# A change to a kernel

A Trainium2 kernel in Tile for eight cores. Each change is traced through the code before it is run; then its result is given, and at the end why.

## The inputs

From the reference program:

~~~python
D_MODEL = 1024
BATCH = 1
SEQ = 128
DEPTH = 2
DEC_BATCH = 1
DEC_SEQ = 512
PAST_LEN = 128
GRID_W = 64
N_HEADS = 8
N_KV = 2
HEAD_DIM = 64
GROUP = N_HEADS // N_KV
ATT_W = N_HEADS * HEAD_DIM
KV_W = N_KV * HEAD_DIM
WINDOW = 128
BLOCK = 128
ROPE_BASE = 10000.0
CONV_W = D_MODEL // 4
CONV_K = 31
POOL_W = D_MODEL // 4
POOL_SIZES = (2, 4, 8, 16)
N_POOL_G = 4
POOL_G = POOL_W // N_POOL_G
SC_W = D_MODEL // 4
SC_K = 3
N_BRANCH = 4
D_FF = 4 * D_MODEL
EPS = 1e-6
NEG = -1e30
SPLIT_SIZES = (CONV_W, CONV_W, POOL_W, SC_W, SC_W, SC_W, ATT_W, KV_W, KV_W, N_BRANCH * D_MODEL)
IN_W = 2 * CONV_W + POOL_W + 3 * SC_W + ATT_W + 2 * KV_W + N_BRANCH * D_MODEL
kernel_name = "hybrid_diffusion_parallel_mixer_step"
_drawn_inputs = setup_float32
def setup_float32(seed: int = 0) -> dict:
    key = jax.random.key(0)
    ks = jax.random.split(key, 32)
    f32 = jnp.float32
    def nrm(i, shape, scale=1.0):
        return jax.random.normal(ks[i], shape, f32) * scale
    L = DEPTH
    return {
        'x_prompt': nrm(0, (BATCH, SEQ, D_MODEL)),
        'x_sample': nrm(1, (DEC_BATCH, DEC_SEQ, D_MODEL)),
        'cache_k': nrm(2, (DEC_BATCH, DEPTH, PAST_LEN, N_KV, HEAD_DIM)),
        'cache_v': nrm(3, (DEC_BATCH, DEPTH, PAST_LEN, N_KV, HEAD_DIM)),
        'c': nrm(4, (DEC_BATCH, D_MODEL)),
        'c_ctx': nrm(5, (D_MODEL,)),
        'w_ada': nrm(6, (L, D_MODEL, 6 * D_MODEL), 0.5 * D_MODEL ** -0.5),
        'b_ada': nrm(7, (L, 6 * D_MODEL), 0.02),
        'g_pre_mix': 1.0 + nrm(8, (L, D_MODEL), 0.05),
        'g_post_mix': 1.0 + nrm(9, (L, D_MODEL), 0.05),
        'g_pre_ffn': 1.0 + nrm(10, (L, D_MODEL), 0.05),
        'g_post_ffn': 1.0 + nrm(11, (L, D_MODEL), 0.05),
        'w_in': nrm(12, (L, D_MODEL, IN_W), D_MODEL ** -0.5),
        'w_conv_a': nrm(13, (L, CONV_K, CONV_W), CONV_K ** -0.5),
        'b_conv_a': nrm(14, (L, CONV_W), 0.02),
        'ln_g_a': 1.0 + nrm(15, (L, CONV_W), 0.05),
        'ln_b_a': nrm(16, (L, CONV_W), 0.02),
        'w_a_out': nrm(17, (L, CONV_W, D_MODEL), CONV_W ** -0.5),
        'w_pool': nrm(18, (L, N_POOL_G, POOL_G, POOL_G), POOL_G ** -0.5),
        'pool_scale': 1.0 + nrm(19, (L, POOL_W), 0.1),
        'w_b_out': nrm(20, (L, POOL_W, D_MODEL), POOL_W ** -0.5),
        'w_sc': nrm(21, (L, SC_K, SC_W), SC_K ** -0.5),
        'w_c_out': nrm(22, (L, SC_W, D_MODEL), SC_W ** -0.5),
        'sink': nrm(23, (L, N_HEADS), 0.5),
        'w_d_out': nrm(24, (L, ATT_W, D_MODEL), ATT_W ** -0.5),
        'w_o': nrm(25, (L, D_MODEL, D_MODEL), D_MODEL ** -0.5),
        'w_ff1': nrm(26, (L, D_MODEL, D_FF), D_MODEL ** -0.5),
        'w_ff2': nrm(27, (L, D_FF, D_MODEL), D_FF ** -0.5),
    }
def setup_float32(seed=0):
    import zlib
    import numpy as np
    out = dict(_drawn_inputs(seed))
    spreads = {}
    factors = {'cache_k': 5.216,
     'cache_v': 4.347,
     'g_post_ffn': 3.008,
     'b_conv_a': 8.0,
     'ln_g_a': 18.434,
     'ln_b_a': 45.789,
     'sink': 53.39,
     'g_post_mix': 2.72,
     'pool_scale': 7.659}
    for name, (base, spread) in spreads.items():
        noise = np.random.default_rng([zlib.crc32(name.encode()), seed]).standard_normal(out[name].shape)
        drawn = base * np.exp(spread * noise) if base else spread * noise
        out[name] = __import__('jax').numpy.asarray(drawn.astype(out[name].dtype))
    for name, factor in factors.items():
        out[name] = (out[name] * factor).astype(out[name].dtype)
    return out
def setup_inputs():
    return {k: jnp.asarray(v).astype(jnp.bfloat16) for k, v in setup_float32(0).items()}
~~~

## The kernel

This version passes the check below. Parts that the changes do not touch are left out, as marked.

~~~python
import numpy as np
import ml_dtypes
import concourse.bass as bass
from concourse import mybir
BF = mybir.dt.bfloat16
F32 = mybir.dt.float32
I32 = mybir.dt.int32
ALU = mybir.AluOpType
ACTF = mybir.ActivationFunctionType
AX = mybir.AxisListType
G8 = [list(range(8))]
EPS = 1e-6
L = 2
C8 = ("core_a", "core_b", "hbm")
def input_shard_spec():
    return {
        "x_prompt": (None, C8, None),
        "x_sample": (None, C8, None),
        "c": (None, C8),
        "c_ctx": (C8,),
        "w_ada": (None, C8, None),
        "sink": (None, C8),
        "w_ff1": (None, None, C8),
        "w_ff2": (None, C8, None),
    }
# ... lines 26 to 52 left out
    corr = np.zeros((8, 32, 16), f)
# ... lines 54 to 67 left out
CH = {"X": (0, 40, ((0, 40, 0),)), "Y": (40, 80, ((40, 64, 0), (64, 80, 1)))}
US, PS_, ZS = 544, 528, 514
def kernel(tc, ins, outs):
# ... lines 71 to 73 left out
    t_taps = nc.inline_tensor(taps_np, name="t_taps")
    t_corr = nc.inline_tensor(corr_np, name="t_corr")
    pid = nc.partition_id()
    V, A, PE, PL, SP = nc.vector, nc.scalar, nc.tensor, nc.gpsimd, nc.sync
    SEQ = {"S": (512, 64), "P": (128, 16)}
    TO = {"S": 0, "P": 64}
    import contextlib
    es = contextlib.ExitStack()
    with es:
        cst = es.enter_context(tc.sbuf_pool(name="cst", bufs=1))
# ... lines 84 to 86 left out
        sm = es.enter_context(tc.sbuf_pool(name="sm", bufs=1))
        psum = es.enter_context(tc.psum_pool(name="psum", bufs=8))
        def ps(dt=F32):
            return psum.tile([128, 512 if dt == F32 else 1024], dt, tag="ps", name="ps")
        paced = []
        group = {"dep": None, "on": False}
        def ld(out, in_, pace=True, q=None):
            inst = (q or SP).dma_start(out=out, in_=in_)
            if group.get("after") is not None:
                sync_dep(inst.ins, group.pop("after"))
            if pace:
                dep = group["dep"] if group["on"] else (paced[-2] if len(paced) >= 2 else None)
                if dep is not None:
                    sync_dep(inst.ins, dep)
                if group["on"]:
                    group["last"] = inst.ins
                else:
                    paced.append(inst.ins)
        def sync_dep(inst, dep):
            tc.add_manual_dep(inst, dep.name, mybir.DependencyInfo(
                mybir.DependencyClass.Sync, mybir.DependencyReason.DATA), reason="pace loads")
        @contextlib.contextmanager
        def one_load():
            group["dep"] = paced[-2] if len(paced) >= 2 else None
            group["on"] = True
            yield
            group["on"] = False
            paced.append(group["last"])
        x_tok = cst.tile([80, 1024], BF, name="x_tok")
        cond = cst.tile([128, 2], BF, name="cond")
        MC = cst.tile([128, 128 * 4 + 32 + 1024], BF, name="MC")
        rows1 = cst.tile([128, 128], BF, name="rows1")
        rows2 = cst.tile([128, 128], BF, name="rows2")
        V.memset(rows2[:], 0.0)
        I = MC[:, 0:128]
        ROT = MC[:, 128:256]
        MPREV = MC[:, 256:384]
        MNEXT = MC[:, 384:512]
        E4 = MC[:, 512:544]
        COS = MC[:, 544:1056]
        SIN = MC[:, 1056:1568]
        ada = {}
        def load_ada(l, ch, pace=True):
            w = wp2.tile([128, 2048], BF, tag="ada", name="ada")
            ld(w[:], ins["w_ada"][l, :, ch * 2048:(ch + 1) * 2048], pace)
            ada[l, ch] = w
        ld(cond[:, 0:1], ins["c"][0].rearrange("(p o) -> p o", o=1), False)
        ld(x_tok[0:64, :], ins["x_sample"][0], False, A)
        ld(cond[:, 1:2], ins["c_ctx"].rearrange("(p o) -> p o", o=1), False)
        load_ada(0, 0, False)
        ld(MC[:, 0:128], t_main[:, 0:128], False, A)
        ld(x_tok[64:80, :], ins["x_prompt"][0], False, A)
# ... lines 139 to 142 left out
        def load_win(l, part, pace=True, after=None):
            wv = ins["w_in"][l].rearrange("(k p) n -> p k n", p=128)
            if part == 0:
                WT = wp1.tile([128, 8, 384], BF, tag="wt", name="wt")
                W_in[l] = [WT, None]
                for off, slot in ((0, 0), (1024, 32)):
                    for h in range(2):
                        ld(WT[:, :, slot + 16 * h:slot + 16 * h + 16], wv[:, :, bass.ds(off + 128 * h + pid * 16, 16)], pace)
                ld(WT[:, :, 64:128], wv[:, :, bass.ds(2176 + (pid // 4) * 64, 64)], pace)
                for off, slot in ((256, 128), (1280, 160), (768, 192), (512, 224)):
                    for h in range(2):
                        ld(WT[:, :, slot + 16 * h:slot + 16 * h + 16], wv[:, :, bass.ds(off + 128 * h + pid * 16, 16)], pace)
                ld(WT[:, :, 256:320], wv[:, :, bass.ds(1536 + pid * 64, 64)], pace)
                ld(WT[:, :, 320:384], wv[:, :, bass.ds(2048 + (pid // 4) * 64, 64)], pace)
            else:
                WG = wp1.tile([128, 8, 512], BF, tag="wg", name="wg")
                W_in[l][1] = WG
                for hh in range(2):
                    if after is not None:
                        group["after"] = after
                    ld(WG[:, :, 256 * hh:256 * hh + 256], wv[:, :, bass.ds(2304 + 256 * hh + pid * 512, 256)], pace)
        load_win(0, 0, False)
        tapsT = cst.tile([128, 4], F32, name="tapsT")
        sinkb = cst.tile([128, L], BF, name="sinkb")
        corr = cst.tile([64, 16], F32, name="corr")
        kcl = {l: (cst.tile([128, 64], BF, name=f"kc{l}"), cst.tile([128, 64], BF, name=f"vc{l}")) for l in range(L)}
        def small_loads():
            for gi, gn in enumerate(("g_pre_ffn", "g_post_ffn")):
                ld(rows2[16 * gi:16 * gi + 16, :], ins[gn].rearrange("l (j p) -> (l j) p", p=128), False, A)
            for gi, gn in enumerate(("ln_g_a", "ln_b_a", "pool_scale")):
                ld(rows2[52 + 4 * gi:56 + 4 * gi, :], ins[gn].rearrange("l (j p) -> (l j) p", p=128), False, A)
            for l in range(L):
                for j in range(4):
                    ni = 8 if j < 3 else 7
                    ld(rows2[32 + 8 * l:32 + 8 * l + ni, 32 * j:32 * j + 32].rearrange("i (h c) -> i h c", h=2),
                       ins["w_conv_a"][l, j:31:4, :].rearrange("i (h c) -> i h c", h=2)[:, :, bass.ds(pid * 16, 16)], False, A)
                ld(rows2[48 + l:49 + l, 0:96].rearrange("o (k h c) -> o k h c", k=3, h=2),
                   ins["w_sc"][l:l + 1].rearrange("o k (h c) -> o k h c", h=2)[:, :, :, bass.ds(pid * 16, 16)], False, A)
                ld(rows2[50 + l:51 + l, 0:32].rearrange("o (h c) -> o h c", h=2),
                   ins["b_conv_a"][l:l + 1].rearrange("o (h c) -> o h c", h=2)[:, :, bass.ds(pid * 16, 16)], False, A)
            ld(tapsT[:], t_taps[bass.ds(pid, 1)].rearrange("o p i -> (o p) i"), False)
            ld(corr[32:64, :], t_corr[bass.ds(pid, 1)].rearrange("o p i -> (o p) i"), False)
            ld(sinkb[:], ins["sink"].rearrange("l o -> o l").broadcast_to([128, L]), False)
            for l in range(L):
                for t, nm in ((kcl[l][0], "cache_k"), (kcl[l][1], "cache_v")):
                    ld(t[:], ins[nm][0, l].rearrange("t k d -> t (k d)")[:, bass.ds((pid // 4) * 64, 64)], False)
        WO = {}
        def load_out(l):
            wb = wp1.tile([128, 2, 1024], BF, tag="wb", name="wb")
            ld(wb[:], ins["w_b_out"][l].rearrange("(h p) n -> p h n", p=128))
            bd = []
            for h in range(2):
                t = wp1.tile([128, 128], BF, tag=f"bd{h}", name=f"bd{h}")
                V.memset(t[:], 0.0)
                for a in range(2):
                    ld(t[64 * a:64 * a + 64, 64 * a:64 * a + 64], ins["w_pool"][l, 2 * h + a])
                bd.append(t)
            wc = wp1.tile([128, 2, 1024], BF, tag="wc", name="wc")
            ld(wc[:], ins["w_c_out"][l].rearrange("(h p) n -> p h n", p=128))
            wa = wp1.tile([128, 2, 1024], BF, tag="wa", name="wa")
            ld(wa[:], ins["w_a_out"][l].rearrange("(h p) n -> p h n", p=128))
            wd = wp1.tile([128, 4, 1024], BF, tag="wd", name="wd")
            with one_load():
              for R in range(8):
                ld(wd[16 * R:16 * R + 16, :, :], ins["w_d_out"][l, 64 * R:64 * R + 64, :].rearrange("(u c) n -> c u n", c=16))
            wo = wp1.tile([128, 8, 1024], BF, tag="wo", name="wo")
            for hh in range(4):
                ld(wo[:, 2 * hh:2 * hh + 2, :], ins["w_o"][l, 256 * hh:256 * hh + 256].rearrange("(h p) n -> p h n", p=128))
            WO[l] = dict(wc=wc, wb=wb, bd=bd, wd=wd, wa=wa, wo=wo)
        WF = {}
        def load_ff(l):
            f1 = wp1.tile([128, 8, 512], BF, tag="f1", name="f1")
            for hh in range(2):
                ld(f1[:, 4 * hh:4 * hh + 4, :], ins["w_ff1"][l, 512 * hh:512 * hh + 512].rearrange("(k p) n -> p k n", p=128))
            f2 = wp1.tile([128, 4, 1024], BF, tag="f2", name="f2")
            for hh in range(2):
                ld(f2[:, 2 * hh:2 * hh + 2, :], ins["w_ff2"][l, 256 * hh:256 * hh + 256].rearrange("(k p) n -> p k n", p=128))
            WF[l] = (f1, f2)
        ones = cst.tile([128, 128], BF, name="ones")
        V.memset(ones[:], 1.0 / 1024)
        ones256 = cst.tile([128, 128], BF, name="ones256")
        V.memset(ones256[:], 1.0 / 256)
        epst = {}
        for m in (2, 8, 32):
            hi = float(np.float32(ml_dtypes.bfloat16(m * EPS)))
            t = cst.tile([128, 2, 80], BF, name=f"eps{m}")
# ... lines 229 to 231 left out
        def add_eps(ps_ap, w, m, on):
            for i in range(2):
                PE.matmul(ps_ap, on[:], epst[m][:, i, 0:w], start=False, stop=(i == 1))
        th = sm.tile([128, 2], F32, tag="th", name="th")
        A.activation(th[:], cond[:], ACTF.Tanh, scale=0.5)
        ch_ = sm.tile([128, 2], F32, tag="ch", name="ch")
        V.tensor_scalar(ch_[:], cond[:], 0.5, None, ALU.mult)
        cs = cst.tile([128, 2], BF, name="cs")
        V.scalar_tensor_tensor(cs[:], th[:], 1.0, ch_[:], ALU.add, ALU.mult)
        def bcast(out_ap, in_ap, pattern, kind, stream=None, sizes=None):
            with tc.collective(replica_groups=G8, shared_outs=[out_ap], sems=1, stream=stream) as cc:
                inc = cc.remote_dma_broadcast_einops(out_ap, in_ap, remote_sem=cc.sems[0], sizes=sizes, **{kind: pattern})
                cc.wait_inc(cc.sems[0], inc, acquire=[out_ap])
        MOD = {l: cst.tile([128, 48, 2], F32, name=f"mod{l}") for l in range(L)}
        MD = {}
        state = {}
        def mods(l, lo, hi):
            w = 32 * (hi - lo)
            pm = ps()
            for ch in range(lo, hi):
                for j in range(16):
                    o = 32 * (ch - lo) + 2 * j
                    PE.matmul(pm[:, o:o + 2], ada[l, ch][:, 128 * j:128 * j + 128], cs[:], start=True, stop=True)
            snd = sm.tile([128, w], F32, tag="msnd", name="msnd")
            V.tensor_copy(snd[:], pm[:, 0:w])
            rcv = sm.tile([128, 8, w], F32, tag="mrcv", name="mrcv")
            bcast(rcv[:], snd[:], "R p f -> S p R f", "repeat")
            state[l, lo] = rcv
        def mods_fin(l, lo, hi):
            rcv = state[l, lo]
            nj = 16 * (hi - lo)
            m = MOD[l][:, 16 * lo:16 * hi, :]
            V.tensor_reduce(m.rearrange("p j c -> p (j c)"), rcv[:].rearrange("p r f -> p f r"), AX.X, ALU.add)
            V.tensor_tensor(m, m, state["col1"][:, 48 * l + 16 * lo:48 * l + 16 * hi].unsqueeze(2).broadcast_to([128, nj, 2]), ALU.add)
            def g(gi):
                c = state["col1"][:, 96 + 16 * gi + 8 * l:104 + 16 * gi + 8 * l] if gi < 2 else \
                    state["col2"][:, 16 * gi - 32 + 8 * l:16 * gi - 24 + 8 * l]
                return c.unsqueeze(2).broadcast_to([128, 8, 2])
            M = MOD[l]
            for which in range(lo, hi):
                if which == 0:
                    a1 = cst.tile([128, 8, 2], F32, name=f"a1_{l}")
                    V.scalar_tensor_tensor(a1[:], M[:, 8:16, :], 1.0, g(0), ALU.add, ALU.mult)
                    MD[l, "A1"] = a1
                    MD[l, "B1"] = M[:, 0:8, :]
                elif which == 1:
                    g1 = cst.tile([128, 8, 2], F32, name=f"g1_{l}")
                    V.tensor_tensor(g1[:], M[:, 16:24, :], g(1), ALU.mult)
                    MD[l, "G1"] = g1
                    MD[l, "B2"] = M[:, 24:32, :]
                else:
                    a2 = cst.tile([128, 8, 2], F32, name=f"a2_{l}")
                    V.scalar_tensor_tensor(a2[:], M[:, 32:40, :], 1.0, g(2), ALU.add, ALU.mult)
                    MD[l, "A2"] = a2
                    g2 = cst.tile([128, 8, 2], F32, name=f"g2_{l}")
                    V.tensor_tensor(g2[:], M[:, 40:48, :], g(3), ALU.mult)
                    MD[l, "G2"] = g2
        mods(0, 0, 1)
        def rsqrt(v, w, tag, out_dt=BF):
            yi = sm.tile([128, w], I32, tag="ryi" + tag, name="ryi")
            V.tensor_scalar(yi[:], v.bitcast(I32), -0.5, 1597463007.0, ALU.mult, ALU.add)
            y = yi[:].bitcast(F32)
            ya = sm.tile([128, w], F32, tag="rya" + tag, name="rya")
            ro_ = sm.tile([128, w], out_dt, tag="rout" + tag, name="rout")
            for it in range(2):
                V.scalar_tensor_tensor(ya[:], v, -0.5, y, ALU.mult, ALU.mult)
                V.tensor_tensor(ya[:], ya[:], y, ALU.mult)
                V.scalar_tensor_tensor(ro_[:] if it == 1 else y, ya[:], 1.5, y, ALU.add, ALU.mult)
            return ro_
        def bck(ap2d, w):
            return ap2d.unsqueeze(1).broadcast_to([128, 8, w])
        def stat(sq, w, m=8):
            pst = ps()
            for k in range(8):
                PE.matmul(pst[:, 0:w], ones[:], sq[:, k, :], start=(k == 0), stop=False)
            add_eps(pst[:, 0:w], w, m, ones)
            return pst[:, 0:w]
        def seg_op(c, out_fn, in_fn, tab, op):
            lo, hi, segs = CH[c]
            for a, b, ci in segs:
                r = V.tensor_tensor(out_fn(a, b), in_fn(a, b), tab[:, :, ci].unsqueeze(2).broadcast_to([128, 8, b - a]), op)
            return r.ins
        def gather_h(hl, c):
            H = act.tile([128, 8, 8, 40], BF, tag="H" + c, name="H" + c)
            bcast(H[:].rearrange("p r k t -> p r (k t)"), hl[:].rearrange("p k t -> p (k t)"), "R p f -> S p R f", "repeat")
            return H
        x = cst.tile([128, 8, 80], F32, name="x")
        pt = ps(BF)
        for k in range(8):
            PE.transpose(pt[:, k * 80:k * 80 + 80], x_tok[:, k * 128:(k + 1) * 128], I[0:80, 0:80])
        sq0 = sm.tile([128, 8, 80], BF, tag="sq0", name="sq0")
# ... lines 323 to 325 left out
        col1 = cst.tile([128, 128], F32, name="col1")
# ... lines 327 to 330 left out
        H = {}
        rs0 = rsqrt(stat(sq0, 80), 80, "0")
        xr = sm.tile([128, 8, 80], BF, tag="xr", name="xr")
        for c in CH:
            seg_op(c, lambda a, b: xr[:, :, a:b], lambda a, b: x[:, :, a:b], MD[0, "A1"], ALU.mult)
        hl_inst = None
        for c in CH:
            lo, hi, segs = CH[c]
            V.tensor_tensor(xr[:, :, lo:hi], xr[:, :, lo:hi], bck(rs0[:, lo:hi], 40), ALU.mult)
            hl = sm.tile([128, 8, 40], BF, tag="hl" + c, name="hl")
            i_ = seg_op(c, lambda a, b: hl[:, :, a - lo:b - lo], lambda a, b: xr[:, :, a:b], MD[0, "B1"], ALU.add)
            hl_inst = hl_inst or i_
            H[c] = gather_h(hl, c)
        small_loads()
        load_win(0, 1, after=hl_inst)
        ld(MC[:, 128:1568], t_main[:, 128:1568])
        load_out(0)
# ... lines 348 to 352 left out
        col2 = cst.tile([128, 128], F32, name="col2")
        WPOOL = cst.tile([128, 4, 32], BF, name="WPOOL")
        WA, WC, kcT = {}, {}, {}
        c2h = cst.tile([128, 16], F32, name="c2h")
        lngb = cst.tile([128, 8], F32, name="lngb")
        sinkf = cst.tile([128, L], F32, name="sinkf")
        nsink = cst.tile([128, L], F32, name="nsink")
        U4 = cst.tile([128, 704], BF, name="U4")
        P4 = cst.tile([128, 672], BF, name="P4")
        Z3 = cst.tile([96, 644], BF, name="Z3")
# ... lines 363 to 365 left out
        def setup_consts():
            pt = ps(BF)
            PE.transpose(pt[:, 0:128], rows2[:], I)
            V.tensor_copy(col2[:], pt[:, 0:128])
            state["col2"] = col2
            V.tensor_tensor(WPOOL[:], tapsT[:].unsqueeze(2).broadcast_to([128, 4, 32]), E4.unsqueeze(1).broadcast_to([128, 4, 32]), ALU.mult)
            V.tensor_scalar(c2h[:], col2[:, 32:48], 0.5, None, ALU.mult)
            V.tensor_scalar(lngb[:], col2[:, 52:60], 0.5, None, ALU.mult)
            for l in range(L):
                wa_ = cst.tile([128, 8, 32], BF, name=f"WA{l}")
                V.tensor_tensor(wa_[:], c2h[:, 8 * l:8 * l + 8].unsqueeze(2).broadcast_to([128, 8, 32]),
                                E4.unsqueeze(1).broadcast_to([128, 8, 32]), ALU.mult)
                WA[l] = wa_
                wc_ = cst.tile([96, 32], BF, name=f"WC{l}")
                V.tensor_scalar(wc_[:], E4[0:96, :], col2[0:96, 48 + l:49 + l], None, ALU.mult)
                WC[l] = wc_
                pt = ps(BF)
                PE.transpose(pt[0:64, 0:128], kcl[l][0][:], I)
                k_ = cst.tile([64, 128], BF, name=f"kcT{l}")
                V.tensor_copy(k_[:], pt[0:64, 0:128])
                kcT[l] = k_
            V.tensor_copy(sinkf[:], sinkb[:])
            V.tensor_scalar(nsink[:], sinkb[:], -1.0, None, ALU.mult)
        kvt = cst.tile([128, L, 2, 64], BF, name="kvt")
        def chain(c, psrc_fn, G, eps, A_, B_, tag, final=None):
# ... lines 391 to 393 left out
            sq = sm.tile([128, 8, 40], BF, tag="sqa" + c, name="sqa")
            A.activation(sq[:].rearrange("p k t -> p (k t)"), pm[:, 0:320], ACTF.Square)
            mg = sm.tile([128, 8, 40], BF, tag="mg" + c, name="mg")
# ... lines 397 to 401 left out
            if final is not None:
                xb = sm.tile([128, 8, 40], BF, tag="hl" + c, name="xb")
# ... lines 404 to 408 left out
            sq2 = sm.tile([128, 8, 40], BF, tag="sqb" + c, name="sqb")
            A.activation(sq2[:], xs, ACTF.Square)
            xa = sm.tile([128, 8, 40], BF, tag="xa" + c, name="xa")
# ... lines 412 to 415 left out
            hl = sm.tile([128, 8, 40], BF, tag="hl" + c, name="hl")
# ... lines 417 to 419 left out
        def fin_out(c, xb):
# ... lines 421 to 423 left out
            so = act.tile([40, 1024], BF, tag="so" + c, name="so")
            V.tensor_copy(so[:, 0:512], pt[0:40, 0:512])
            A.copy(so[:, 512:1024], pt[0:40, 512:1024])
            ro = wp1.tile([40, 8, 1024], BF, tag="wo", name="ro")
# ... lines 428 to 434 left out
        def step(g):
            next(g, None)
        def run_layer(l, H, prev):
            WT, WG = W_in[l]
            def proj(c, lhs):
                p = ps()
                for k in range(8):
                    PE.matmul(p[:, 0:320], lhs(k), H[c][:, :, k, :], start=(k == 0), stop=(k == 7))
                return p
            E0 = act.tile([64, 8, 80], BF, tag="E0", name="E0")
            E1 = act.tile([128, 8, 80], BF, tag="E1", name="E1")
            tg = act.tile([32, 8, 80], BF, tag="tg", name="tg")
            qkS = act.tile([128, 8, 64], BF, tag="qkS", name="qkS")
            qkP = act.tile([128, 8, 16], BF, tag="qkP", name="qkP")
            vTS = act.tile([128, 8, 64], BF, tag="vTS", name="vTS")
            vTP = act.tile([128, 8, 16], BF, tag="vTP", name="vTP")
            sABC = act.tile([96, 8, 80], BF, tag="sABC", name="sABC")
            sD = act.tile([64, 8, 80], BF, tag="sD", name="sD")
            def rt(p, p0=0, p1=128):
                return p[p0:p1, 0:320].rearrange("p (r t) -> p r t", t=40)
            def seqparts(c):
                return [("S", 0, 40, 0, 40)] if c == "X" else [("S", 0, 24, 40, 64), ("P", 24, 40, 0, 16)]
            def T2(c):
                p = proj(c, lambda k: WT[:, k, 256:384])
                for s, a, b, da, db in seqparts(c):
                    A.copy((qkS if s == "S" else qkP)[:, :, da:db], rt(p)[:, :, a:b])
            def T0(c):
                lo, hi, _ = CH[c]
                p = proj(c, lambda k: WT[:, k, 0:128])
                A.copy(E0[:, :, lo:hi], rt(p, 0, 64))
                for s, a, b, da, db in seqparts(c):
                    A.copy((vTS if s == "S" else vTP)[64:128, :, da:db], rt(p, 64, 128)[:, :, a:b])
            def T1(c):
                lo, hi, _ = CH[c]
                p = proj(c, lambda k: WT[:, k, 128:256])
                A.activation(tg[:, :, lo:hi], rt(p, 0, 32), ACTF.Tanh, scale=0.5)
                A.copy(E1[:, :, lo:hi], rt(p))
            sG = {c: act.tile([128, 8, 4, 40], BF, tag="sG" + c, name="sG") for c in CH}
            RG = {c: act.tile([128, 32, 40], BF, tag="RG" + c, name="RG") for c in CH}
            def gate(c, g):
                p = proj(c, lambda k: WG[:, k, 128 * g:128 * g + 128])
                A.activation(sG[c][:, :, g, :], rt(p), ACTF.Tanh, scale=0.5)
            def send_gates(c):
                bcast(RG[c][:].rearrange("p (r j) t -> p r (j t)", r=8), sG[c][:].rearrange("p r j t -> p r (j t)"), "R p S f -> S p R f", "rearrange")
# ... lines 479 to 481 left out
            if l == 0:
                setup_consts()
# ... lines 484 to 490 left out
            T2("Y")
            qT = {s: act.tile([64, SEQ[s][0]], BF, tag="qT" + s, name="qT") for s in SEQ}
            kT = {s: act.tile([64, SEQ[s][0]], BF, tag="kT" + s, name="kT") for s in SEQ}
# ... lines 494 to 498 left out
            t1 = act.tile([128, 512], BF, tag="rt1", name="rt1")
            V.tensor_tensor(t1[:], qkb, COS, ALU.mult)
            t2 = act.tile([128, 512], BF, tag="rt2", name="rt2")
            V.tensor_tensor(t2[:], rp[:], SIN, ALU.mult)
            V.tensor_tensor(kT["S"][:], t1[64:128, :], t2[64:128, :], ALU.add)
            V.tensor_tensor(qT["S"][:], t1[0:64, :], t2[0:64, :], ALU.add)
            qkPf = qkP[:].rearrange("p r t -> p (r t)")
            V.tensor_copy(qT["P"][:], qkPf[0:64, :])
            V.tensor_copy(kT["P"][:], qkPf[64:128, :])
            for s, (n, tr) in SEQ.items():
                ct_ = slice(TO[s], TO[s] + tr)
                def dst(t, o0):
                    o = o0 + (0 if s == "S" else (US if t is U4 else PS_ if t is P4 else ZS))
                    return t[0:32, o:o + n].rearrange("p (r t) -> p r t", r=8)
# ... lines 513 to 517 left out
            for s, blocks in (("S", (0, 1)), ("S", (2, 3)), ("P", (0,))):
# ... lines 519 to 522 left out
                mx = sm.tile([128, ng], F32, tag="mx" + tg_, name="mx")
# ... lines 524 to 546 left out
                nm = sm.tile([128, ng], F32, tag="nm" + tg_, name="nm")
                V.tensor_scalar(nm[:], mx[:], -0.125, nsink[:, l:l + 1], ALU.mult, ALU.min)
                sums = sm.tile([128, ng], F32, tag="sums" + tg_, name="sums")
                Pm = []
                for bi, b in enumerate(blocks):
                    pb = act.tile([128, 512], BF, tag="pb", name="pb", bufs=5)
                    A.activation(pb[:, 0:wid[bi]], scs[bi][:, 0:wid[bi]], ACTF.Exp, bias=nm[:, bi:bi + 1], scale=0.125, accum_out=sums[:, bi:bi + 1])
                    Pm.append(pb)
                esk = sm.tile([128, ng], F32, tag="esk" + tg_, name="esk")
                A.activation(esk[:], nm[:], ACTF.Exp, bias=sinkf[:, l:l + 1])
                V.tensor_tensor(sums[:], sums[:], esk[:], ALU.add)
                rr = sm.tile([128, ng], F32, tag="rr" + tg_, name="rr")
# ... lines 559 to 565 left out
            for j in range(1, 4):
                V.tensor_copy(U4[32 * j:32 * j + 32, 15 - j:704 - j], U4[0:32, 15:704])
            gate("Y", 1)
            Vt = {}
            for s in SEQ:
                n, tr = SEQ[s]
                nb = n // 128
                vf = (vTS if s == "S" else vTP)[:].rearrange("p r t -> p (r t)")
# ... lines 574 to 576 left out
                Vt[s] = act.tile([128, nb, 64], BF, tag="Vt" + s, name="Vt")
                A.copy(Vt[s][:].rearrange("p b d -> p (b d)"), pv[:, 0:64 * nb])
            for s in SEQ:
# ... lines 580 to 587 left out
                edge = sm.tile([64, 2, 8], F32, tag="edge" + s, name="edge")
# ... lines 589 to 593 left out
                V.tensor_tensor(sABC[32:64].rearrange("p r (b e) -> p (r b) e", e=8)[:, eb0:eb1 + 1:eb1 - eb0, :], edge[32:64], ue_, ALU.subtract)
                pc = ps()
                PE.matmul(pc[64:96, 0:n], WC[l][:], Z3[:, zo:zo + n], start=True, stop=True)
                V.tensor_tensor(sABC[64:96, :, sl], pc[64:96, 0:n].rearrange("p (r t) -> p r t", r=8), E1[64:96, :, sl], ALU.mult)
                pa = ps()
                for i in range(8):
                    PE.matmul(pa[0:32, 0:n], WA[l][:, i, :], U4[:, uo + 4 * i:uo + 4 * i + n], start=(i == 0), stop=(i == 7))
                A.activation(sABC[0:32, :, sl], pa[0:32, 0:n].rearrange("p (r t) -> p r t", r=8), ACTF.Identity, bias=col2[0:32, 50 + l:51 + l])
            RABC = act.tile([128, 6, 80], BF, tag="RABC", name="RABC")
            RD = act.tile([128, 4, 80], BF, tag="RD", name="RD")
            bcast(RABC[:], sABC[:], "R (i c) S t -> S (R c) i t", "rearrange", sizes={"c": 16})
            po = {s: None for s in SEQ}
            def att_out(s, b):
                n, tr = SEQ[s]
                if b == 0:
                    po[s] = ps()
                Pm, w, rr = att[s, b]
                dg = sm.tile([128, 128], BF, tag="dg", bufs=2, name="dg")
                V.tensor_scalar(dg[:], I, rr, None, ALU.mult)
                ptp = ps()
                nk = w // 128
                for j in range(nk):
                    PE.matmul(ptp[:, 128 * j:128 * j + 128], Pm[:, 128 * j:128 * j + 128], dg[:], start=True, stop=True)
                pts = act.tile([128, 512], BF, tag="pts", name="pts", bufs=3)
                (A.copy if b % 2 else V.tensor_copy)(pts[:, 0:w], ptp[:, 0:w])
                if s == "S":
                    lo = max(0, b - 1)
                    vs = [Vt[s][:, lo + j, :] for j in range(nk - 1)] + [kcl[l][1][:]]
                else:
                    vs = [Vt[s][:, 0, :]]
                for j in range(nk):
                    PE.matmul(po[s][0:64, 128 * b:128 * b + 128], vs[j], pts[:, 128 * j:128 * j + 128], start=(j == 0), stop=(j == nk - 1))
            def att_fin(s):
                n, tr = SEQ[s]
                V.tensor_copy(sD[:, :, TO[s]:TO[s] + tr], po[s][0:64, 0:n].rearrange("p (r t) -> p r t", r=8))
            gate("Y", 2)
            gate("Y", 3)
            send_gates("Y")
            att_out("S", 0)
            att_out("S", 1)
            Xa = RABC[:, 0:2, :]
            pmn = ps()
            for h in range(2):
                PE.matmul(pmn[:, 0:80], ones256[:], Xa[:, h, :], start=(h == 0), stop=(h == 1))
            d = sm.tile([128, 2, 80], F32, tag="lnd", name="lnd")
            V.tensor_tensor(d[:], Xa, pmn[:, 0:80].unsqueeze(1).broadcast_to([128, 2, 80]), ALU.subtract)
            dq = sm.tile([128, 2, 80], BF, tag="lndq", name="lndq")
            A.activation(dq[:], d[:], ACTF.Square)
            att_out("S", 2)
            pvr = ps()
            for h in range(2):
                PE.matmul(pvr[:, 0:80], ones256[:], dq[:, h, :], start=(h == 0), stop=False)
# ... lines 646 to 648 left out
            aT = sm.tile([128, 2, 80], BF, tag="lnaT", name="lnaT")
            for h in range(2):
                V.tensor_scalar(d[:, h, :], d[:, h, :], lngb[:, 2 * l + h:2 * l + h + 1], lngb[:, 4 + 2 * l + h:5 + 2 * l + h], ALU.mult, ALU.add)
            lt = sm.tile([128, 2, 80], F32, tag="lnt", name="lnt")
            A.activation(lt[:], d[:], ACTF.Tanh)
            V.scalar_tensor_tensor(aT[:], lt[:], 1.0, d[:], ALU.add, ALU.mult)
            att_out("S", 3)
            att_fin("S")
            att_out("P", 0)
            att_fin("P")
            bcast(RD[:], sD[:], "R (u c) S t -> S (R c) u t", "rearrange", sizes={"c": 16})
            W = WO[l]
            wbf = W["wb"]
            for h in range(2):
                pt = ps(BF)
                PE.transpose(pt[:, 0:128], W["bd"][h][:], I)
                bdt = sm.tile([128, 128], BF, tag="bdt", name="bdt", bufs=2)
                A.activation(bdt[:], pt[:, 0:128], ACTF.Copy, scale=col2[:, 60 + 2 * l + h:61 + 2 * l + h])
                for hh in range(2):
                    pw = ps()
                    PE.matmul(pw[:], bdt[:], W["wb"][:, h, 512 * hh:512 * hh + 512], start=True, stop=True)
                    A.copy(wbf[:, h, 512 * hh:512 * hh + 512], pw[:])
            M = {c: act.tile([128, 8, 40], BF, tag="M" + c, name="M") for c in CH}
            def mix(br, c):
                lo, hi, _ = CH[c]
                wt, nk, rhs = {2: (W["wc"], 2, lambda k: RABC[:, 4 + k, lo:hi]),
                               1: (wbf, 2, lambda k: RABC[:, 2 + k, lo:hi]),
                               0: (W["wa"], 2, lambda k: aT[:, k, lo:hi]),
                               3: (W["wd"], 4, lambda k: RD[:, k, lo:hi])}[br]
                Mf = M[c][:].rearrange("p k t -> p (k t)")
                pp = ps()
                for ct in range(8):
                    for k in range(nk):
                        PE.matmul(pp[:, 40 * ct:40 * ct + 40], wt[:, k, 128 * ct:128 * ct + 128], rhs(k), start=(k == 0), stop=(k == nk - 1))
                gsl = RG[c][:, 8 * br:8 * br + 8, :].rearrange("p k t -> p (k t)")
                if br == 2:
                    V.scalar_tensor_tensor(Mf, gsl, 1.0, pp[:, 0:320], ALU.add, ALU.mult)
                else:
                    tm = sm.tile([128, 320], BF, tag="tm", bufs=2, name="tm")
                    V.scalar_tensor_tensor(tm[:], gsl, 1.0, pp[:, 0:320], ALU.add, ALU.mult)
                    V.tensor_tensor(Mf, Mf, tm[:], ALU.add)
# ... lines 690 to 697 left out
            def wo_fn(M):
                def f():
                    pm = ps()
                    for ct in range(8):
                        for k in range(8):
                            PE.matmul(pm[:, 40 * ct:40 * ct + 40], W["wo"][:, k, 128 * ct:128 * ct + 128], M[:, k, :], start=(k == 0), stop=(k == 7))
                    return pm
                return f
            def mix_chain(c, M):
                return chain(c, wo_fn(M), lambda: MD[l, "G1"], 32, lambda: MD[l, "A2"], lambda: MD[l, "B2"], "m")
# ... lines 708 to 726 left out
            F, SF, RF = {}, {}, {}
            def ff1(c, j):
                if j == 0:
                    F[c] = act.tile([128, 4, 320], BF, tag="F" + c, name="F")
                p = ps()
                for k in range(8):
                    PE.matmul(p[:, 0:320], f1[:, k, 128 * j:128 * j + 128], H2[c][:, :, k, :], start=(k == 0), stop=(k == 7))
                rl = sm.tile([128, 320], BF, tag="rl", bufs=2, name="rl")
                A.activation(rl[:], p[:, 0:320], ACTF.Relu)
                V.tensor_tensor(F[c][:, j, :], rl[:], rl[:], ALU.mult)
            def ff2(c, ct):
                if ct == 0:
                    SF[c] = act.tile([128, 8, 8, 40], BF, tag="sf" + c, name="sf")
                p = ps()
                for k in range(4):
                    PE.matmul(p[:, 0:320], f2[:, k, 128 * ct:128 * ct + 128], F[c][:, k, :], start=(k == 0), stop=(k == 3))
                (V.tensor_copy if ct % 4 == 1 else A.copy)(SF[c][:, :, ct, :], rt(p))
            def ff_send(c):
                RF[c] = act.tile([128, 8, 8, 40], BF, tag="rf" + c, name="rf")
                bcast(RF[c][:].rearrange("p r c t -> p r (c t)"), SF[c][:].rearrange("p r c t -> p r (c t)"), "R p S f -> S p R f", "rearrange")
            def sum_fn(c):
                def f():
                    pf = ps()
                    for R in range(8):
                        PE.matmul(pf[:, 0:320], I, RF[c][:, R, :, :].rearrange("p c t -> p (c t)"), start=(R == 0), stop=(R == 7))
                    return pf
                return f
            last = l == L - 1
            def ff_chain(c):
                return chain(c, sum_fn(c), lambda: MD[l, "G2"], 8, lambda: MD[l + 1, "A1"], lambda: MD[l + 1, "B1"], "f",
                             final=fin_out if last else None)
# ... lines 758 to 784 left out
            if last:
                kvr = act.tile([128, 8, 256], BF, tag="kvr", name="kvr")
# ... lines 787 to 794 left out
        prev = None
# ... lines 796 to 798 left out
~~~

## The check

Each version is built for the chip and then run in the instruction-level simulator with its race detector on. The run must end, and the outputs must be finite and agree with the reference within bounds. A version can fail by a data race, a semaphore race, a deadlock, NaN or inf, wrong values, a read of memory that it has not written, or a refusal by the build. The simulator fills memory that was never written with NaN and refuses most reads of bytes that still belong to an earlier tile. Tile gives a tile its slot at its first write; tiles of one tag take their slots in the order in which the code first writes them, while other ready work may be reordered; a deadlock over slots is found when the kernel is built.

## Change 1, to the kernel above

~~~diff
--- before.py
+++ after.py
@@ -130,6 +130,9 @@
             w = wp2.tile([128, 2048], BF, tag="ada", name="ada")
             ld(w[:], ins["w_ada"][l, :, ch * 2048:(ch + 1) * 2048], pace)
             ada[l, ch] = w
+        warm = cst.tile([128, 1], F32, name="warm")
+        V.memset(warm[:], 0.0)
+        A.activation(warm[:], warm[:], ACTF.Tanh)
         ld(cond[:, 0:1], ins["c"][0].rearrange("(p o) -> p o", o=1), False)
         ld(x_tok[0:64, :], ins["x_sample"][0], False, A)
         ld(cond[:, 1:2], ins["c_ctx"].rearrange("(p o) -> p o", o=1), False)
@@ -145,6 +148,8 @@
             if part == 0:
                 WT = wp1.tile([128, 8, 384], BF, tag="wt", name="wt")
                 W_in[l] = [WT, None]
+                ld(WT[:, :, 256:320], wv[:, :, bass.ds(1536 + pid * 64, 64)], pace)
+                ld(WT[:, :, 320:384], wv[:, :, bass.ds(2048 + (pid // 4) * 64, 64)], pace)
                 for off, slot in ((0, 0), (1024, 32)):
                     for h in range(2):
                         ld(WT[:, :, slot + 16 * h:slot + 16 * h + 16], wv[:, :, bass.ds(off + 128 * h + pid * 16, 16)], pace)
@@ -152,8 +157,6 @@
                 for off, slot in ((256, 128), (1280, 160), (768, 192), (512, 224)):
                     for h in range(2):
                         ld(WT[:, :, slot + 16 * h:slot + 16 * h + 16], wv[:, :, bass.ds(off + 128 * h + pid * 16, 16)], pace)
-                ld(WT[:, :, 256:320], wv[:, :, bass.ds(1536 + pid * 64, 64)], pace)
-                ld(WT[:, :, 320:384], wv[:, :, bass.ds(2048 + (pid // 4) * 64, 64)], pace)
             else:
                 WG = wp1.tile([128, 8, 512], BF, tag="wg", name="wg")
                 W_in[l][1] = WG
@@ -166,23 +169,22 @@
         sinkb = cst.tile([128, L], BF, name="sinkb")
         corr = cst.tile([64, 16], F32, name="corr")
         kcl = {l: (cst.tile([128, 64], BF, name=f"kc{l}"), cst.tile([128, 64], BF, name=f"vc{l}")) for l in range(L)}
+        RW = {l: cst.tile([35, 32], BF, name=f"rw{l}") for l in range(L)}
         def small_loads():
             for gi, gn in enumerate(("g_pre_ffn", "g_post_ffn")):
                 ld(rows2[16 * gi:16 * gi + 16, :], ins[gn].rearrange("l (j p) -> (l j) p", p=128), False, A)
             for gi, gn in enumerate(("ln_g_a", "ln_b_a", "pool_scale")):
-                ld(rows2[52 + 4 * gi:56 + 4 * gi, :], ins[gn].rearrange("l (j p) -> (l j) p", p=128), False, A)
+                ld(rows2[32 + 4 * gi:36 + 4 * gi, :], ins[gn].rearrange("l (j p) -> (l j) p", p=128), False, A)
             for l in range(L):
-                for j in range(4):
-                    ni = 8 if j < 3 else 7
-                    ld(rows2[32 + 8 * l:32 + 8 * l + ni, 32 * j:32 * j + 32].rearrange("i (h c) -> i h c", h=2),
-                       ins["w_conv_a"][l, j:31:4, :].rearrange("i (h c) -> i h c", h=2)[:, :, bass.ds(pid * 16, 16)], False, A)
-                ld(rows2[48 + l:49 + l, 0:96].rearrange("o (k h c) -> o k h c", k=3, h=2),
-                   ins["w_sc"][l:l + 1].rearrange("o k (h c) -> o k h c", h=2)[:, :, :, bass.ds(pid * 16, 16)], False, A)
-                ld(rows2[50 + l:51 + l, 0:32].rearrange("o (h c) -> o h c", h=2),
-                   ins["b_conv_a"][l:l + 1].rearrange("o (h c) -> o h c", h=2)[:, :, bass.ds(pid * 16, 16)], False, A)
-            ld(tapsT[:], t_taps[bass.ds(pid, 1)].rearrange("o p i -> (o p) i"), False)
-            ld(corr[32:64, :], t_corr[bass.ds(pid, 1)].rearrange("o p i -> (o p) i"), False)
-            ld(sinkb[:], ins["sink"].rearrange("l o -> o l").broadcast_to([128, L]), False)
+                rw = RW[l]
+                def hc(ap):
+                    return ap.rearrange("i (h c) -> i h c", h=2)
+                ld(hc(rw[0:31, :]), hc(ins["w_conv_a"][l])[:, :, bass.ds(pid * 16, 16)], False, A)
+                ld(hc(rw[31:32, :]), hc(ins["b_conv_a"][l:l + 1])[:, :, bass.ds(pid * 16, 16)], False, A)
+                ld(hc(rw[32:35, :]), hc(ins["w_sc"][l])[:, :, bass.ds(pid * 16, 16)], False, A)
+            ld(tapsT[:], t_taps[bass.ds(pid, 1)].rearrange("o p i -> (o p) i"), False, A)
+            ld(corr[32:64, :], t_corr[bass.ds(pid, 1)].rearrange("o p i -> (o p) i"), False, A)
+            ld(sinkb[:], ins["sink"].rearrange("l o -> o l").broadcast_to([128, L]), False, A)
             for l in range(L):
                 for t, nm in ((kcl[l][0], "cache_k"), (kcl[l][1], "cache_v")):
                     ld(t[:], ins[nm][0, l].rearrange("t k d -> t (k d)")[:, bass.ds((pid // 4) * 64, 64)], False)
@@ -330,18 +332,27 @@
         mods_fin(0, 0, 1)
         H = {}
         rs0 = rsqrt(stat(sq0, 80), 80, "0")
+        small_loads()
         xr = sm.tile([128, 8, 80], BF, tag="xr", name="xr")
         for c in CH:
             seg_op(c, lambda a, b: xr[:, :, a:b], lambda a, b: x[:, :, a:b], MD[0, "A1"], ALU.mult)
         hl_inst = None
+        hls = {}
         for c in CH:
             lo, hi, segs = CH[c]
             V.tensor_tensor(xr[:, :, lo:hi], xr[:, :, lo:hi], bck(rs0[:, lo:hi], 40), ALU.mult)
             hl = sm.tile([128, 8, 40], BF, tag="hl" + c, name="hl")
             i_ = seg_op(c, lambda a, b: hl[:, :, a - lo:b - lo], lambda a, b: xr[:, :, a:b], MD[0, "B1"], ALU.add)
             hl_inst = hl_inst or i_
-            H[c] = gather_h(hl, c)
-        small_loads()
+            hls[c] = hl
+            H[c] = act.tile([128, 8, 8, 40], BF, tag="H" + c, name="H" + c)
+        def flat(t):
+            return t[:].rearrange("p r k t -> p r (k t)")
+        with tc.collective(replica_groups=G8, shared_outs=[flat(H[c]) for c in CH], sems=2) as cc:
+            incs = [cc.remote_dma_broadcast_einops(flat(H[c]), hls[c][:].rearrange("p k t -> p (k t)"), remote_sem=cc.sems[i],
+                                                   repeat="R p f -> S p R f") for i, c in enumerate(CH)]
+            for i, c in enumerate(CH):
+                cc.wait_inc(cc.sems[i], incs[i], acquire=[flat(H[c])])
         load_win(0, 1, after=hl_inst)
         ld(MC[:, 128:1568], t_main[:, 128:1568])
         load_out(0)
@@ -353,7 +364,7 @@
         col2 = cst.tile([128, 128], F32, name="col2")
         WPOOL = cst.tile([128, 4, 32], BF, name="WPOOL")
         WA, WC, kcT = {}, {}, {}
-        c2h = cst.tile([128, 16], F32, name="c2h")
+        c2h = cst.tile([128, 32], F32, name="c2h")
         lngb = cst.tile([128, 8], F32, name="lngb")
         sinkf = cst.tile([128, L], F32, name="sinkf")
         nsink = cst.tile([128, L], F32, name="nsink")
@@ -369,15 +380,25 @@
             V.tensor_copy(col2[:], pt[:, 0:128])
             state["col2"] = col2
             V.tensor_tensor(WPOOL[:], tapsT[:].unsqueeze(2).broadcast_to([128, 4, 32]), E4.unsqueeze(1).broadcast_to([128, 4, 32]), ALU.mult)
-            V.tensor_scalar(c2h[:], col2[:, 32:48], 0.5, None, ALU.mult)
-            V.tensor_scalar(lngb[:], col2[:, 52:60], 0.5, None, ALU.mult)
+            V.tensor_scalar(lngb[:], col2[:, 32:40], 0.5, None, ALU.mult)
+            pr = ps()
+            for l in range(L):
+                for j in range(4):
+                    PE.matmul(pr[32 * j:32 * j + 32, 16 * l:16 * l + 8], RW[l][0:31, :], I[0:31, j:j + 29:4], start=True, stop=True, skip_group_check=True)
+                    if j < 3:
+                        PE.matmul(pr[32 * j:32 * j + 32, 16 * l + 8:16 * l + 9], RW[l][32:35, :], I[32:35, 32 + j:33 + j], start=True, stop=True, skip_group_check=True)
+                PE.matmul(pr[0:32, 16 * l + 9:16 * l + 10], RW[l][0:32, :], I[0:32, 31:32], start=True, stop=True, skip_group_check=True)
+            for l in range(L):
+                V.tensor_scalar(c2h[:, 16 * l:16 * l + 8], pr[:, 16 * l:16 * l + 8], 0.5, None, ALU.mult)
+                V.tensor_copy(c2h[0:96, 16 * l + 8:16 * l + 9], pr[0:96, 16 * l + 8:16 * l + 9])
+                V.tensor_copy(c2h[0:32, 16 * l + 9:16 * l + 10], pr[0:32, 16 * l + 9:16 * l + 10])
             for l in range(L):
                 wa_ = cst.tile([128, 8, 32], BF, name=f"WA{l}")
-                V.tensor_tensor(wa_[:], c2h[:, 8 * l:8 * l + 8].unsqueeze(2).broadcast_to([128, 8, 32]),
+                V.tensor_tensor(wa_[:], c2h[:, 16 * l:16 * l + 8].unsqueeze(2).broadcast_to([128, 8, 32]),
                                 E4.unsqueeze(1).broadcast_to([128, 8, 32]), ALU.mult)
                 WA[l] = wa_
                 wc_ = cst.tile([96, 32], BF, name=f"WC{l}")
-                V.tensor_scalar(wc_[:], E4[0:96, :], col2[0:96, 48 + l:49 + l], None, ALU.mult)
+                V.tensor_scalar(wc_[:], E4[0:96, :], c2h[0:96, 16 * l + 8:16 * l + 9], None, ALU.mult)
                 WC[l] = wc_
                 pt = ps(BF)
                 PE.transpose(pt[0:64, 0:128], kcl[l][0][:], I)
@@ -480,7 +501,8 @@
             T0("X")
             T1("X")
             if l == 0:
-                setup_consts()
+                with tc.issue_after(hl_inst):
+                    setup_consts()
             for g in range(4):
                 if prev is not None and g in (0, 1, 3):
                     step(prev)
@@ -488,6 +510,17 @@
             if prev is not None:
                 H["Y"] = state["H", "Y", "f"]
             send_gates("X")
+            W = WO[l]
+            wbf = W["wb"]
+            for h in range(2):
+                pt = ps(BF)
+                PE.transpose(pt[:, 0:128], W["bd"][h][:], I)
+                bdt = sm.tile([128, 128], BF, tag="bdt", name="bdt", bufs=2)
+                A.activation(bdt[:], pt[:, 0:128], ACTF.Copy, scale=col2[:, 40 + 2 * l + h:41 + 2 * l + h])
+                for hh in range(2):
+                    pw = ps()
+                    PE.matmul(pw[:], bdt[:], W["wb"][:, h, 512 * hh:512 * hh + 512], start=True, stop=True)
+                    A.copy(wbf[:, h, 512 * hh:512 * hh + 512], pw[:])
             T2("Y")
             qT = {s: act.tile([64, SEQ[s][0]], BF, tag="qT" + s, name="qT") for s in SEQ}
             kT = {s: act.tile([64, SEQ[s][0]], BF, tag="kT" + s, name="kT") for s in SEQ}
@@ -566,6 +599,7 @@
             for j in range(1, 4):
                 V.tensor_copy(U4[32 * j:32 * j + 32, 15 - j:704 - j], U4[0:32, 15:704])
             gate("Y", 1)
+            gate("Y", 2)
             Vt = {}
             for s in SEQ:
                 n, tr = SEQ[s]
@@ -595,27 +629,32 @@
                 pc = ps()
                 PE.matmul(pc[64:96, 0:n], WC[l][:], Z3[:, zo:zo + n], start=True, stop=True)
                 V.tensor_tensor(sABC[64:96, :, sl], pc[64:96, 0:n].rearrange("p (r t) -> p r t", r=8), E1[64:96, :, sl], ALU.mult)
+                if s == "S":
+                    gate("Y", 3)
                 pa = ps()
                 for i in range(8):
                     PE.matmul(pa[0:32, 0:n], WA[l][:, i, :], U4[:, uo + 4 * i:uo + 4 * i + n], start=(i == 0), stop=(i == 7))
-                A.activation(sABC[0:32, :, sl], pa[0:32, 0:n].rearrange("p (r t) -> p r t", r=8), ACTF.Identity, bias=col2[0:32, 50 + l:51 + l])
+                A.activation(sABC[0:32, :, sl], pa[0:32, 0:n].rearrange("p (r t) -> p r t", r=8), ACTF.Identity, bias=c2h[0:32, 16 * l + 9:16 * l + 10])
             RABC = act.tile([128, 6, 80], BF, tag="RABC", name="RABC")
             RD = act.tile([128, 4, 80], BF, tag="RD", name="RD")
             bcast(RABC[:], sABC[:], "R (i c) S t -> S (R c) i t", "rearrange", sizes={"c": 16})
             po = {s: None for s in SEQ}
-            def att_out(s, b):
-                n, tr = SEQ[s]
-                if b == 0:
-                    po[s] = ps()
+            def att_pt(s, b):
                 Pm, w, rr = att[s, b]
                 dg = sm.tile([128, 128], BF, tag="dg", bufs=2, name="dg")
                 V.tensor_scalar(dg[:], I, rr, None, ALU.mult)
                 ptp = ps()
-                nk = w // 128
-                for j in range(nk):
+                for j in range(w // 128):
                     PE.matmul(ptp[:, 128 * j:128 * j + 128], Pm[:, 128 * j:128 * j + 128], dg[:], start=True, stop=True)
                 pts = act.tile([128, 512], BF, tag="pts", name="pts", bufs=3)
                 (A.copy if b % 2 else V.tensor_copy)(pts[:, 0:w], ptp[:, 0:w])
+                att[s, b] = (pts, w)
+            def att_pv(s, b):
+                n, tr = SEQ[s]
+                if b == 0:
+                    po[s] = ps()
+                pts, w = att[s, b]
+                nk = w // 128
                 if s == "S":
                     lo = max(0, b - 1)
                     vs = [Vt[s][:, lo + j, :] for j in range(nk - 1)] + [kcl[l][1][:]]
@@ -626,11 +665,10 @@
             def att_fin(s):
                 n, tr = SEQ[s]
                 V.tensor_copy(sD[:, :, TO[s]:TO[s] + tr], po[s][0:64, 0:n].rearrange("p (r t) -> p r t", r=8))
-            gate("Y", 2)
-            gate("Y", 3)
             send_gates("Y")
-            att_out("S", 0)
-            att_out("S", 1)
+            att_pt("S", 0)
+            att_pt("S", 1)
+            att_pv("S", 0)
             Xa = RABC[:, 0:2, :]
             pmn = ps()
             for h in range(2):
@@ -639,7 +677,8 @@
             V.tensor_tensor(d[:], Xa, pmn[:, 0:80].unsqueeze(1).broadcast_to([128, 2, 80]), ALU.subtract)
             dq = sm.tile([128, 2, 80], BF, tag="lndq", name="lndq")
             A.activation(dq[:], d[:], ACTF.Square)
-            att_out("S", 2)
+            att_pt("S", 2)
+            att_pv("S", 1)
             pvr = ps()
             for h in range(2):
                 PE.matmul(pvr[:, 0:80], ones256[:], dq[:, h, :], start=(h == 0), stop=False)
@@ -652,22 +691,14 @@
             lt = sm.tile([128, 2, 80], F32, tag="lnt", name="lnt")
             A.activation(lt[:], d[:], ACTF.Tanh)
             V.scalar_tensor_tensor(aT[:], lt[:], 1.0, d[:], ALU.add, ALU.mult)
-            att_out("S", 3)
+            att_pt("S", 3)
+            att_pv("S", 2)
+            att_pt("P", 0)
+            att_pv("S", 3)
             att_fin("S")
-            att_out("P", 0)
+            att_pv("P", 0)
             att_fin("P")
             bcast(RD[:], sD[:], "R (u c) S t -> S (R c) u t", "rearrange", sizes={"c": 16})
-            W = WO[l]
-            wbf = W["wb"]
-            for h in range(2):
-                pt = ps(BF)
-                PE.transpose(pt[:, 0:128], W["bd"][h][:], I)
-                bdt = sm.tile([128, 128], BF, tag="bdt", name="bdt", bufs=2)
-                A.activation(bdt[:], pt[:, 0:128], ACTF.Copy, scale=col2[:, 60 + 2 * l + h:61 + 2 * l + h])
-                for hh in range(2):
-                    pw = ps()
-                    PE.matmul(pw[:], bdt[:], W["wb"][:, h, 512 * hh:512 * hh + 512], start=True, stop=True)
-                    A.copy(wbf[:, h, 512 * hh:512 * hh + 512], pw[:])
             M = {c: act.tile([128, 8, 40], BF, tag="M" + c, name="M") for c in CH}
             def mix(br, c):
                 lo, hi, _ = CH[c]
~~~

### Trace

1. Hunks in the diff's order.
- `warm`, [128,1] F32 in `cst`: memset, then Tanh in place.
- `load_win`: the q/k slices of `WT` load first.
- `RW[l]`, [35,32] BF: raw taps, bias and short-conv rows. `rows2` rows 32:44 now hold ln_g, ln_b and pool_scale. Three loads move to queue A.
- `small_loads()` moves before `xr`. The two H gathers become one collective with `sems=2`.
- `c2h` grows to 32 columns and is filled from PSUM tile `pr` by small matmuls on `RW` and `I`. WA, WC and the conv bias now read `c2h`.
- `setup_consts` runs under `tc.issue_after(hl_inst)`.
- The `bd`/`wb` folding moves to after `send_gates("X")`.
- `gate("Y", 2)` and `gate("Y", 3)` move earlier.
- `att_out` splits into `att_pt` and `att_pv`.

2. `warm`: the memset writes all 128 rows before the Tanh reads them, and `cst` is already open. It holds 4 bytes per partition. Closed.

3. The `WT` reorder keeps the same column ranges: 0:64, 64:128, 128:256, 256:320 and 320:384. Together they cover 384, and no two overlap.

4. Are all `RW` bytes written? `hc(rw[0:31, :])` takes w_conv_a[l], 31×256, viewed as [31,2,128] and cut to 16 columns at pid*16, giving [31,2,16] against 31×(2×16). Row 31 takes the bias and rows 32:35 take w_sc. All 35 rows are written through `RW[l]`, before `setup_consts` in code order, so Tile's read-after-write tracking orders them.

5. `rows2`: gi=0 fills 32:36, gi=1 fills 36:40 and gi=2 fills 40:44, each 2 layers × 2 halves. After the transpose, `lngb` takes columns 32:40, so index 2l+h is ln_g and 4+2l+h is ln_b. The folding uses 40+2l+h, at most 43. These match. Unwritten rows keep the memset's 0.

6. Tap selection: `I[0:31, j:j+29:4]` selects columns j, j+4, …, j+28, which is 8 columns. For j=0, column i picks tap 4i. For j=3, i=7, column 31 has no 1 in rows 0:31 and gives 0, as the old 7-row load did. For w_sc, `I[32:35, 32+j:33+j]` picks row 32+j, landing on partitions 32j, which is the old 96-row layout. The bias uses column 31 over rows 0:32. The values are right if each product lands.

7. Which parts of `pr` are read? Columns 16l:16l+8 on 128 partitions come from j=0..3. Column 16l+8 on 0:96 comes from j=0..2. Column 16l+9 on 0:32 comes from the bias matmul. All are written. Each start clears only written-bits over the bank and its quadrants, not data, as the Trainium skill's PSUM page states, and nothing accumulates here. The repeated starts therefore lose no data.

8. Where do these matmuls sit in the PE array? `RW[l][0:31, :]` and `I[0:31, …]` start at partition 0 with K=31, so they occupy row tile 0. `RW[l][32:35, :]` and `I[32:35, …]` start at partition 32 with K=3, so they occupy row tile 32. Operand starts agree and 32 is a legal start. The output starts at 32j, so the column tile is 32j.

For l=0, j=0:
- matmul 1: array tile (0,0), writing `pr[0:32, 0:8]`;
- matmul 2: array tile (32,0), writing `pr[0:32, 8:9]`.

For j=1, tiles (0,32) and (32,32) both write quadrant 1. For j=2 the pair meets in quadrant 2; j=3 has only row tile 0. The bias then uses (0,0). l=1 repeats this at columns 16..25, all in the one 2 KiB bank of `pr`.

9. Is anything ordering matmul 1 against matmul 2? Both are TensorE instructions on one tile, so Tile gives them queue order only. Queue order does not close this: the Trainium skill's TensorE page says matmuls on distinct row groups run concurrently, about 4 ns apart. The PSUM page says different row tiles may not access one bank at the same time, that software must synchronise them, and that two such writes of one tiling mode into one bank × quadrant raise the collision. Ends also follow program order, but the writes overlap while both stream. `skip_group_check=True` concerns accumulation groups and adds no wait. No instruction on another engine stands between the two in code, and both need only `RW` and `I`. The pairs (0,32j) and (32,32j) are therefore unordered writes to one bank and quadrant, for three values of j in each layer.

10. Could a wait on `RW` separate them? Matmul 1 waits for the tap load and matmul 2 for the w_sc load. That may space the first pair by chance. By j=1 both loads have landed, so the pair j=1 has no such gap.

11. Collective: two broadcasts, `cc.sems[0]` for X and `cc.sems[1]` for Y, each with its own wait. Both are issued before either wait, so no core holds back a send another awaits. `hls[c]` keeps each source alive.

12. `issue_after(hl_inst)`: `hl_inst` is a V instruction traced earlier, so added edges point backwards on V and form no cycle.

13. Folding: for l=0, `load_out(0)` is traced earlier and `col2` is written in `setup_consts`. For l=1 the call that fills `WO[1]` is in left-out lines; unresolved. `wbf` aliases `wb`, and each half is read by its matmul before `A.copy` overwrites it.

14. Attention: the `pts` order is S0, S1, S2, S3, P0 with 3 slots. The fourth needs pv(S,0), placed before it. The fifth needs pv(S,1), also before it. `po["S"]` holds one of eight banks until `att_fin`. `att[s, b]` is unpacked as three before it becomes a pair. No cycle.

15. Gates: Y,2 and Y,3 still precede `send_gates("Y")`, and g=3 fires once, at s="S". Closed.

16. Ranking: the values work out and the moved reads keep their writers, apart from the unseen `load_out(1)`. The one fault is in `setup_consts`: two row tiles write the same bank and quadrant of `pr` with queue order only. It is met in layer 0. The forecast is a PSUM conflict between TensorE writes; what remains uncertain is whether the detector flags row tiles that meet in one bank.

Verdict before the run: it fails with a data race (chance of passing: 32 in 100).

### Result

The version failed with a data race.

~~~text
concourse.bass_interp.WorkerRaceCondition: Worker process crashed during simulation: 1 (exit code 1), 2 (exit code 1), 3 (exit code 1), 4 (exit code 1), 5 (exit code 1), 6 (exit code 1), 7 (exit code 1), 8 (exit code 1)
Worker 1 raised bass_rust.PsumBankConflict: PSUM bank conflict (core 0): PE WRITE(ps_399) and the earlier PE WRITE(ps_399) both use PSUM bank 0, partitions 0-31, and nothing orders them: the earlier instruction is PE instruction #122 and engine PE is only synchronized with PE instructions through #70. PSUM collision: two Tensor Engine matmuls from different row tiles (stationary operands at SBUF partitions 0 and 32, tiling mode 32x32) write the same PSUM bank quadrant (partitions 0-31 and 0-31) without ordering. The PE array runs different row tiles of one tiling mode concurrently; on trn2 thi [cut]
Prior Instruction I-400 :  PE Matmult wait:S[DVE_88]>=15 out=[dt.float32@ps_399_set:[[512, 32], [1, 8]]] in=[dt.bfloat16@MC_121_set:[[1568, 31], [4, 8]], dt.bfloat16@rw0_161_set:[[32, 31], [1, 32]]] start_tensor_calc=True stop_tensor_calc=True tile_size=(32, 32) tile_position=(0, 0) ldweights=False  layer=timed_kernel
Current Instruction I-401 :  PE Matmult out=[dt.float32@ps_399_set+8:[[512, 32], [1, 1]]] in=[dt.bfloat16@MC_121_set+50208:[[1568, 3], [1, 1]], dt.bfloat16@rw0_161_set+1024:[[32, 3], [1, 32]]] start_tensor_calc=True stop_tensor_calc=True tile_size=(32, 32) tile_position=(32, 0) ldweights=False  layer=timed_kernel
Prior Instruction Traceback:
File "kernel.py", line 828, in kernel
H, prev = run_layer(l, H, prev)
File "kernel.py", line 505, in run_layer
setup_consts()
File "kernel.py", line 387, in setup_consts
PE.matmul(pr[32 * j:32 * j + 32, 16 * l:16 * l + 8], RW[l][0:31, :], I[0:31, j:j + 29:4], start=True, stop=True, skip_group_check=True)
~~~

## Trying a fix

Step 9 found it: I-400 is the j=0 tap matmul at tile (0, 0), I-401 the w_sc matmul at (32, 0). Both write ps_399, which is `pr`, in bank 0, partitions 0-31; PE #122 is unordered beyond #70. Separate banks cure every pair.

~~~diff
--- before.py
+++ after.py
@@ -383,13 +383,14 @@
             V.tensor_scalar(lngb[:], col2[:, 32:40], 0.5, None, ALU.mult)
             pr = ps()
+            prc = ps()
             for l in range(L):
                 for j in range(4):
                     PE.matmul(pr[32 * j:32 * j + 32, 16 * l:16 * l + 8], RW[l][0:31, :], I[0:31, j:j + 29:4], start=True, stop=True, skip_group_check=True)
                     if j < 3:
-                        PE.matmul(pr[32 * j:32 * j + 32, 16 * l + 8:16 * l + 9], RW[l][32:35, :], I[32:35, 32 + j:33 + j], start=True, stop=True, skip_group_check=True)
+                        PE.matmul(prc[32 * j:32 * j + 32, 16 * l + 8:16 * l + 9], RW[l][32:35, :], I[32:35, 32 + j:33 + j], start=True, stop=True, skip_group_check=True)
                 PE.matmul(pr[0:32, 16 * l + 9:16 * l + 10], RW[l][0:32, :], I[0:32, 31:32], start=True, stop=True, skip_group_check=True)
             for l in range(L):
                 V.tensor_scalar(c2h[:, 16 * l:16 * l + 8], pr[:, 16 * l:16 * l + 8], 0.5, None, ALU.mult)
-                V.tensor_copy(c2h[0:96, 16 * l + 8:16 * l + 9], pr[0:96, 16 * l + 8:16 * l + 9])
+                V.tensor_copy(c2h[0:96, 16 * l + 8:16 * l + 9], prc[0:96, 16 * l + 8:16 * l + 9])
                 V.tensor_copy(c2h[0:32, 16 * l + 9:16 * l + 10], pr[0:32, 16 * l + 9:16 * l + 10])
             for l in range(L):
~~~

`pr` now receives only row tile 0 and `prc` only row tile 32, in both layers. They are live together, so they hold different banks, and their columns and values stay the same. The new tile takes one more of eight PSUM slots, but its readers need only vector copies, so no slot cycle appears. The build finished before, which also settles that `WO[1]` exists. A later race hidden by the early stop remains the main risk. Chance of passing: 84 in 100.

The patched version passed the check.

The pass confirms that the printed conflict is gone, that no later fault was hidden behind it, and that the eight slots suffice; it was a simulator pass, and the patched version was not run on a chip. The patch cures the fault: the two row tiles now write different banks, so they need no order between them. It gives up one more PSUM slot for a short time and keeps the whole change. No other printed place needs mending.

## Why change 1 failed

The Trainium skill's PSUM page gives the rule: different row tiles may not access one bank at the same time, and software must synchronise them. Before the change, `w_sc` went through `rows2` and one full transpose into `col2`, so no second row tile wrote beside it. A chip would be at risk too: that page reports error 1004 at four or more columns per matmul and silently wrong sums at one or two.

The trace in hindsight. The forecast before the first run was right. Steps 8 and 9 decided it, and step 6's taps hold. The result settles the doubt in step 16: the detector does flag two row tiles of one tiling mode that write the same bank and quadrant without ordering. Step 10 gave each matmul a wait on its own load; the message prints only a `DVE_88` wait on the first matmul and none on the second, so it neither shows nor rules out a gap for the first pair. Step 13 left the filling of `WO[1]` to left-out lines; the patched version keeps that order and passes.

To carry over. When small matmuls are packed into one PSUM tile, check the start partition of each stationary operand: two row tiles of one tiling mode writing the same bank and quadrant need an order beyond the TensorE queue; a PSUM tile each, as here, is one way to keep them from meeting.
